# A change to a kernel

A Trainium2 kernel in raw Bass. Each change is traced through the code before it is run; then its result is given, and at the end why.

## The inputs

From the reference program:

~~~python
D_MODEL = 1024
BATCH = 1
SEQ = 256
DEPTH = 1
GRID_W = 64
CTX_LEN = 256
RET_HEADS = 8
RET_QK_DIM = 64
RET_V_DIM = 128
RET_QK_WIDTH = RET_HEADS * RET_QK_DIM
RET_V_WIDTH = RET_HEADS * RET_V_DIM
CHUNK = 128
ROPE_BASE = 10000.0
FOURIER_GROUPS = 4
FOURIER_GROUP_DIM = 128
FOURIER_WIDTH = FOURIER_GROUPS * FOURIER_GROUP_DIM
Q_OFF = 0
K_OFF = Q_OFF + RET_QK_WIDTH
V_OFF = K_OFF + RET_QK_WIDTH
G_OFF = V_OFF + RET_V_WIDTH
F_OFF = G_OFF + RET_V_WIDTH
IN_COLS = F_OFF + FOURIER_WIDTH
N_BRANCHES = 2
FFN_DIM = 2816
CONV_W = 3
N_MOD = 6
EPS = 1e-6
CHUNK_2 = 64
RMS_EPS = 1e-6
RW_HEADS = 8
RW_HEAD_DIM = 64
RW_WIDTH = RW_HEADS * RW_HEAD_DIM
RW_DECAY_LORA = 64
RW_AAA_LORA = 64
RW_GATE_LORA = 128
RW_GN_EPS = 64e-5
ML_HEADS = 4
ML_HEAD_DIM = 128
ML_WIDTH = ML_HEADS * ML_HEAD_DIM
ML_CONV = 4
ML_NORM_EPS = 1e-5
N_BRANCH = 2
PEER_HEADS = 8
PEER_KEYS = 128
PEER_EXPERTS = PEER_KEYS * PEER_KEYS
PEER_QDIM = 256
PEER_HALF = PEER_QDIM // 2
PEER_TOPK = 16
def setup_inputs(seed=0):
    out = dict(first_inputs(seed))
    for name, value in second_inputs(seed + 1).items():
        if name != "x":
            out[name + "_2"] = value
    return out
def setup_inputs(seed=0):
    import zlib
    import numpy as np
    out = dict(_drawn_inputs(seed))
    spreads = {}
    factors = {'b_mod': 2.731,
     'b_branch_gate': 36.556,
     'conv_b': 6.423,
     'norm1_g_2': 2.767,
     'rw_a0_2': 3.164,
     'rw_k_k_2': 64.0,
     'rw_k_a_2': 4.749,
     'rw_gn_w_2': 41.584,
     'rw_gn_b_2': 41.92,
     'ml_conv_q_b_2': 59.304,
     'ml_conv_k_b_2': 63.312,
     'ml_b_i_2': 64.0,
     'ml_norm_w_2': 39.84,
     'gate_b_2': 7.488,
     'norm2_g_2': 25.536,
     'final_g_2': 7.718}
    for name, (base, spread) in spreads.items():
        noise = np.random.default_rng([zlib.crc32(name.encode()), seed]).standard_normal(out[name].shape)
        drawn = base * np.exp(spread * noise) if base else spread * noise
        out[name] = __import__('jax').numpy.asarray(drawn.astype(out[name].dtype))
    for name, factor in factors.items():
        out[name] = (out[name] * factor).astype(out[name].dtype)
    return out
~~~

## The kernel

This version passes the check below. Parts that the changes do not touch are left out, as marked.

~~~python
from contextlib import ExitStack
import numpy as np
import concourse.bass as bass
from concourse import mybir
P = 128
D = 1024
KD = D // P
# ... lines 8 to 15 stand in the diff
ALU = mybir.AluOpType
ACT = mybir.ActivationFunctionType
AX = mybir.AxisListType.X
EXP_HALF = float(np.exp(-0.5))
PAGES = [("mod", 8), ("q", 2), ("k", 2), ("v", 4), ("g", 4), ("f", 2), ("bg", 8), ("ro", 4), ("fo", 2),
         ("wo", 4), ("up", 22), ("dn", 11), ("lora", 1), ("rkv", 6), ("mqk", 4), ("mv", 2), ("mo", 2),
         ("gt", 8), ("pm", 2), ("pr", 2), ("w2", 4), ("wq", 8), ("early", EARLY // 2), ("first", (EARLY - 2) // 2),
         ("peer", 129 - EARLY)]
PAGE = {}
NPAGES = 0
for _name, _n in PAGES:
    PAGE[_name] = NPAGES
    NPAGES += _n
# ... lines 29 to 31 left out
NWHOLE = PAGE["first"] - WHOLE0
def piece_no(p):
    return 2 * (p - SPLIT0) if p < WHOLE0 else 2 * (p - SPLIT0 - NWHOLE)
TURNS = [("q", 2), ("k", 4), ("v", 8), ("g", 4), ("f", 2), ("bg", 8), ("ro", 4), ("fo", 4), ("wo", 4), ("up", 22),
         ("dn", 4), ("lora", 1), ("rkv", 6), ("mqk", 4), ("mv", 2), ("mo", 2), ("if", 1), ("gt", 8), ("pm", 4),
         ("pr", 4), ("w2", 4), ("wq", 8), ("peer", 128)]
TURN = {}
_t = 0
for _name, _n in TURNS:
    TURN[_name] = _t
# ... lines 42 to 63 left out
PCONST = [("ident", 128), ("ones", 128), ("bones", 128), ("iota", 128)]
CP, NP_ = widths(PCONST)
SEMS = """acc_free0 acc_free1 x_in mod_used lo_ready fin_out out_dma c_silu stat1 mod2_step mod2_mm w_if_ready const1_in
 decay_exp decay_m ffn_ready gelu_done gated gated_hi x_new mqk_pad bon_in w_exp rk_ready const2_in gram_sb
 p1_mm mt_ready places place_no placed hi_ready g_mm selt_sb piece_used acc_ready hn_mm hn_sq hn_sqmm
# ... lines 69 to 72 left out
 key_mm selt_ready selt_mm oh_ready row_hot g_sb a_ready experts_done ach hn_cs hn_ln hn_root xfin c_in cols_in
 lg_ready root1 hraw h_hi wctx_arg wctx w_q part_hi decay_arg conv_mid conv_u mqk_conv lf_abs lf_ln mqk_taps
 m_arg m_exp zs_ready kk_root scan_done g_arg g_exp row_square fg_in fin_sq fin_root dch h_new part_in up_chain
 a_chain ret_ready mg_ready y_ready mod2_in0 mod2_in1""".split()
def build(nc, t, out):
    with ExitStack() as ctx:
        S = {n: ctx.enter_context(nc.semaphore(n)) for n in dict.fromkeys(SEMS)}
        loaded = [ctx.enter_context(nc.semaphore(f"page_loaded{i}")) for i in range(RING)]
        acc_free = [S["acc_free0"], S["acc_free1"]]
        B0 = 16512
        SPARE = (SCRATCH + 128 - B0) // 4
# ... lines 84 to 86 left out
        early = place("early", SPARE, [EARLY, L])
# ... lines 88 to 92 left out
        ring = place("ring", 38912, [RING, 2, 8, P])
        piece = place("piece", 45056, [2, 3, 8, P], F32R)
# ... lines 95 to 98 left out
        ps = ctx.enter_context(nc.psum_tensor("ps", [P, 8, 512], F32))
# ... lines 100 to 104 left out
        ident = pc[:, 0:128]
        ones = pc[:, 128:256]
        bones = pc[:, 256:384]
        iota = pc[:, 384:512]
        def c1(name, r=None, **kw):
            v = at(4096 + C1[name][0], C1[name][1])
            return v.rearrange(r, **kw) if r else v
        def c2(name, r=None, **kw):
            v = at(28672 + C2[name][0], C2[name][1])
            return v.rearrange(r, **kw) if r else v
        def w3(off, a, b=L):
            return arena[:, off:off + a * b].rearrange("p (a b) -> p a b", a=a)
        def pair(name, hi, lo, a):
# ... lines 118 to 124 stand in the diff
        mg_r = pair("mg", 22016, 25088, 8)
        ffn_r = pair("ffn", 0, 10752, 22)
        y_r = pair("y", 10752, 12800, 4)
        ym_r = pair("ym", 36864, 37888, 4)
        mg2_r = pair("mg2", 4096, 6144, 8)
        xctx = w3(0, 8)
        sq1 = at(8704, 4096).rearrange("p (k n) -> p k n", k=8)
        gates = w3(8704, 16)
        sg = w3(12800, 8)
        v_tok = w3(14848, 2, 1024)
        qraw = w3(16896, 8)
        qk = w3(18944, 8)
        kc_tok = w3(20992, 2, 512)
# ... lines 138 to 207 left out
        topi = at(12800, 512).rearrange("p (t g n) -> p t g n", t=2, g=16)
        topf = at(13312, 512).rearrange("p (t g n) -> p t g n", t=2, g=16)
        cand = at(13824, 448).rearrange("p (s t n) -> p s t n", s=2, t=2)
        best = at(17920, 256).rearrange("p (t g n) -> p t g n", t=2, g=8)
        posi = at(18176, 256).rearrange("p (t g n) -> p t g n", t=2, g=8)
        place_i = at(18432, 64).rearrange("p (c t n) -> p c t n", c=2, t=2).bitcast(U32)
        place_w = at(18624, 64).rearrange("p (c t n) -> p c t n", c=2, t=2)
        place_eq = [at(off, 1024).rearrange("p (a k j) -> p a k j", a=4, k=16) for off in (19456, 20480)]
        place_f = [at(off, 64).rearrange("p (c t n) -> p c t n", c=2, t=2) for off in (18496, 18560)]
        eqb = at(19456, 2048)
        selv = at(21504, 768).rearrange("p (t c n) -> p t c n", t=2, c=3)
        gsm = at(22272, 64)
        subk = at(28672, 2048).rearrange("p (g n) -> p g n", g=16)
# ... lines 221 to 227 stand in the diff
        gelu_t = at(0, 512, late).rearrange("p (b n) -> p b n", b=2)
        a_r = late_r[:, 768:1792].rearrange("p (c b n) -> p c b n", c=2, b=2)
        fin = at(0, 2048)
        mod = small[:, 0:96].rearrange("p (m c) -> p m c", c=2)
        csil = small[:, 96:112].rearrange("p (k c) -> p k c", c=2)
        gain = small[:, 112:128].rearrange("p (k c) -> p k c", c=2)
        lgpair = small[:, 128:136]
        lgrow = small[:, 136:152]
        wctx = small[:, 152:184].rearrange("p (t n) -> p t n", t=2)
        gain2 = small[:, 184:192]
        wend = small[:, 192:208].rearrange("p (j c) -> p j c", j=4)
        ucol = small[:, 208:216]
        ar2 = at(21024, 2048).rearrange("p (m a n) -> p m a n", m=8, a=2)
# ... lines 241 to 249 left out
        def _(sp):
            def page(p, i=0):
                sp.dma_start(ring[:, p % RING], t["stream"][p + RING * i]).then_inc(loaded[p % RING], 16)
# ... lines 253 to 257 left out
            for p in range(RING, SPLIT0 + RING):
                sp.wait_ge(S["mod_used"], p - RING + 1)
                page(p)
            def pages_split(p0, n, done):
                rounds = n // RING
                with sp.Fori(0, rounds) as i:
                    for u in range(RING):
                        sp.wait_ge(S["lo_ready"], 2 * RING * i + (done + 2 * u + 2))
                        page(p0 + u, i)
                for u in range(RING * rounds, n):
                    sp.wait_ge(S["lo_ready"], done + 2 * u + 2)
                    page(p0 + u)
            pages_split(SPLIT0 + RING, WHOLE0 - SPLIT0, 0)
            for n in range(NWHOLE):
                T = TURN["wq"] + n if n < 8 else TURN["peer"] + 2 * (n - 8) + 1
                sp.wait_ge(acc_free[T % 2], T // 2 + 1)
                page(WHOLE0 + RING + n)
            pages_split(PAGE["first"] + RING, NPAGES - PAGE["first"] - RING, 2 * (WHOLE0 - SPLIT0))
# ... lines 276 to 280 left out
        def _(pool):
# ... lines 282 to 296 left out
            def gated_page(u, i=0):
# ... lines 298 to 301 left out
                pool.wait_ge(acc_free[T % 2], T // 2 + 1 + LOOP // 2 * i)
                g.tensor_tensor(v, ga[:, b, :], v, ALU.mult).then_inc(S["gated"], 1)
                pool.wait_ge(S["gated_hi"], n + 1)
                hi, lo = (ffn_r[q][:, bass.ds(n, 1), :].rearrange("p a n -> p (a n)") for q in range(2))
                g.tensor_tensor(lo, v, hi.bitcast(F32), ALU.subtract).then_inc(S["ffn_ready"], 1)
            with pool.Fori(0, 3) as i:
# ... lines 308 to 326 left out
                    g.tensor_tensor(mt[:, 4 * gr:4 * gr + 4, :], gram[:, 4 * gr:4 * gr + 4, 0, :], m,
                                    ALU.mult).then_inc(S["mt_ready"], 1)
            def number(hh):
                pool.wait_ge(S["places"], hh + 1)
                e = place_eq[hh % 2]
                for c in range(2):
                    g.tensor_tensor(e[:, 2 * c:2 * c + 2], e[:, 2 * c:2 * c + 2],
                                    topf[:, :, 2 * hh + c, :].unsqueeze(2).to_broadcast([P, 2, 16, 16]),
                                    ALU.mult).then_inc(S["place_no"], 1)
                steps = 5 * hh + 2
                for m in (8, 4, 2):
                    pool.wait_ge(S["place_no"], steps)
                    g.tensor_tensor(e[:, :, :, 0:m], e[:, :, :, 0:m], e[:, :, :, m:2 * m], ALU.add).then_inc(S["place_no"], 1)
# ... lines 340 to 345 stand in the diff
                return piece_no(p)
            def three(o, a, b, start, stop, skip=False):
                m = mm(o, a[1], b[0], start=start, stop=False, skip_group_check=skip)
                mm(o, a[0], b[0], start=False, stop=False, skip_group_check=skip)
                mm(o, a[0], b[1], start=False, stop=stop, skip_group_check=skip)
                return m, mm_last[0]
            mm_last = [None]
            def mm(*args, **kw):
                mm_last[0] = nc.tensor.matmul(*args, **kw)
                return mm_last[0]
            def part(c, k):
                return piece[:, 0, c % 3, k, :], piece[:, 1, c % 3, k, :]
            def piece_in(c, i=0):
                pe.wait_ge(S["lo_ready"], c + 1 + 2 * LOOP * i)
            def turn(T, i=0):
                v = T // 2 + LOOP // 2 * i
                if not (isinstance(v, int) and v <= 0):
                    pe.wait_ge(acc_free[T % 2], v)
            def wide(p, T, rhs, ctx):
                turn(T)
                if ctx:
                    turn(T + 1)
                for s in range(2):
                    c = piece_of(p) + s
                    piece_in(c)
                    w = [piece[:, q, c % 3].rearrange("p k m -> p (k m)").rearrange("p (k m) -> p k m", k=4) for q in range(2)]
                    for b, lhs in enumerate((h, hctx_r)[:1 + ctx]):
                        for e in range(2):
                            half = slice(e * P, (e + 1) * P)
                            for kk in range(4):
# ... lines 376 to 380 left out
                                first, last = three(ps[:, (T + b) % 2, e * L:(e + 1) * L], a, m_, k == 0 and e == 0, k == 7,
                                                    True)
                                if b == 0 and e == 0 and kk == 0:
                                    first.then_inc(S["piece_used"], 1)
                        if s == 1:
                            last.then_inc(S["acc_ready"], 1)
# ... lines 387 to 389 left out
            def fm_piece(c, o, rhs, i=0, ready=None):
                piece_in(c, i)
                for k in range(8):
                    if ready:
                        tile_in(k, *ready)
                    first, last = three(o, part(c, k), (rhs[0][:, k, :], rhs[1][:, k, :]), k == 0, k == 7)
                    if k == 0:
                        first.then_inc(S["piece_used"], 1)
                return last
            def fm_page(p, T, rhs, i=0, ready=None):
                turn(T, i)
# ... lines 401 to 403 left out
                last.then_inc(S["acc_ready"], 1)
            def whole(p, s, o, ready=None):
                if s == 0:
                    pe.wait_ge(loaded[p % RING], 16 * (p // RING + 1))
                for k in range(8):
                    if ready:
                        tile_in(k, *ready)
                    m = mm(o, ring[:, p % RING, s, k, :], h_full[:, k, :], start=k == 0, stop=k == 7)
                return m
            def fm_pages(name, n, rhs, ready=None):
                rounds = n // LOOP if n >= 2 * LOOP else 0
                if rounds:
                    with pe.Fori(0, rounds) as i:
# ... lines 417 to 420 left out
            def packed(name, T, K, rhs, ready, tiles=8, units=None):
                for n in units or range(tiles * K):
# ... lines 423 to 425 left out
                    if tile % 2 == 0 and k == 0:
                        turn(T + tile // 2)
                    if ready and tile == 0:
                        tile_in(k, *ready)
                    first, last = three(ps[:, (T + tile // 2) % 2, (tile % 2) * L:(tile % 2 + 1) * L], part(c, n % 8),
                                        (rhs[0][:, k, :], rhs[1][:, k, :]), k == 0, k == K - 1)
                    if n % 8 == 0:
                        first.then_inc(S["piece_used"], 1)
                    if tile % 2 == 1 and k == K - 1:
                        last.then_inc(S["acc_ready"], 1)
# ... lines 436 to 457 left out
            for g in range(4):
                for q in range(2):
                    p = 2 * g + q
                    pe.wait_ge(loaded[p % RING], 16 * (p // RING + 1))
                    for k in range(4):
                        m = mm(ps[0:2, 4 + g, :], csil[:, 4 * q + k, :], ring[:, p % RING, k // 2, 4 * (k % 2):4 * (k % 2) + 4, :],
# ... lines 464 to 582 left out
            turn(T)
# ... lines 584 to 586 left out
            m.then_inc(S["acc_ready"], 1)
# ... lines 588 to 762 left out
            def key_scores(n):
                T = TURN["wq"] + n
                pe.wait_ge(acc_free[T % 2], T // 2 + 1)
                if n >= 2:
                    pe.wait_ge(S["key_sb"], n - 1)
                for e in range(4):
                    m = mm(ps[:, 6 + n % 2, e * P:(e + 1) * P], qP[:, 2 * n + e % 2, (e // 2) * P:(e // 2 + 1) * P],
                           subk[:, 2 * n + e % 2, :], start=True, stop=True)
                m.then_inc(S["key_mm"], 1)
            for n in range(8):
                T = TURN["wq"] + n
                turn(T)
                for s in range(2):
                    m = whole(PAGE["wq"] + n, s, ps[:, T % 2, s * L:(s + 1) * L], ("hraw", 32) if n + s == 0 else None)
                m.then_inc(S["acc_ready"], 1)
# ... lines 778 to 793 stand in the diff
                pe.wait_ge(S["selt_ready"], tt + 1)
                pe.wait_ge(S["placed"], 8)
# ... lines 796 to 822 stand in the diff
                fm_piece(c, ps[:, (T0 + e) % 2, 0:L], h, i).then_inc(S["acc_ready"], 1)
            def down(e, c, i=0):
                piece_in(c, i)
                pe.wait_ge(S["a_ready"], e + 1 + LOOP * i)
                for tt in range(2):
                    tok = slice(tt * P, (tt + 1) * P)
                    for half in range(2):
                        o = ps[:, 2 + 2 * tt + half, :]
                        a = a_r[:, 0, e % 2, tok], a_r[:, 1, e % 2, tok]
                        v = [piece[:, q, c % 3, 4 * half:4 * half + 4, :] for q in range(2)]
                        end = isinstance(i, int) and e == P - 1
                        f = mm(o, a[1], v[0], start=False, stop=False, skip_group_check=True)
                        if tt == 0 and half == 0:
                            f.then_inc(S["piece_used"], 1)
# ... lines 837 to 840 left out
            pe.wait_ge(S["g_sb"], L // 4)
            pe.wait_ge(S["h_new"], 24)
            for e in range(EARLY - 2):
                down(e, C0 + e)
            with pe.Fori(0, (P - EARLY) // LOOP) as i:
                for u in range(LOOP):
                    down(EARLY - 2 + u, C1 + 2 * u, i)
                    up(EARLY + u, C1 + 2 * u + 1, i)
            down(P - 2, C1 + 2 * (P - EARLY))
            down(P - 1, C1 + 2 * (P - EARLY) + 1)
        @block.scalar
        def _(act):
            A = nc.scalar.activation
            steps = [0]
            def ac(ins):
                steps[0] += 1
                ins.then_inc(S["ach"], 1)
                act.wait_ge(S["ach"], steps[0])
            def split(p, i=0):
                for s in range(2):
                    c = piece_no(p) + s
                    if s == 0:
                        act.wait_ge(loaded[p % RING], 16 * (p // RING + 1 + LOOP // RING * i))
                    if c >= 2 or not isinstance(i, int):
                        act.wait_ge(S["piece_used"], c - 1 + 2 * LOOP * i)
                    A(piece[:, 0, c % 3], ring[:, p % RING, s], ACT.Copy).then_inc(S["hi_ready"], 1)
            def stage(name, n, epilogue=None):
                rounds = n // LOOP if n >= 2 * LOOP else 0
                if rounds:
                    for u in range(LOOP):
                        split(PAGE[name] + u + 1)
                        epilogue(u, 0)
                    with act.Fori(1, rounds) as i:
                        for u in range(LOOP):
                            split(PAGE[name] + u + 1, i)
                            epilogue(u, i)
                for u in range(LOOP * rounds, n):
                    if PAGE[name] + u + 1 != WHOLE0:
                        split(PAGE[name] + u + 1)
                    if epilogue:
                        epilogue(u, 0)
            def evac(T, dst, func=ACT.Copy, src=slice(0, 512), i=0, per=0, **kw):
                act.wait_ge(S["acc_ready"], T + 1 + 2 * per * i)
                A(dst, ps[:, T % 2, src], func, **kw).then_inc(acc_free[T % 2], 1)
            def head_norm(src, sqb, pairs, base, banks, n, eps, between=None):
                for q in range(pairs):
                    act.wait_ge(S["hn_cs"], base + q + 1)
                    A(sqb[:, 2 * q:2 * q + 2, :], src[:, 2 * q:2 * q + 2, :], ACT.Square).then_inc(S["hn_sq"], 1)
# ... lines 889 to 891 left out
                for q in range(pairs):
                    act.wait_ge(S["hn_sqmm"], base + q + 1)
                    A(sqb[:, 2 * q:2 * q + 2, :], ps[:, banks[q], :].rearrange("p (a n) -> p a n", a=2), ACT.Ln,
                      scale=1.0 / n, bias=eps).then_inc(S["hn_ln"], 1)
                for q in range(pairs):
                    act.wait_ge(S["hn_ln"], base + q + 1)
                    A(sqb[:, 2 * q:2 * q + 2, :], sqb[:, 2 * q:2 * q + 2, :], ACT.Exp, scale=-0.5).then_inc(S["hn_root"], 1)
            def x_squares(u, name=None):
                if name:
                    T = TURN[name] + u
                    act.wait_ge(acc_free[T % 2], T // 2 + 1)
                else:
                    act.wait_ge(S["xfin"], 2 * u + 2)
                A(sq[:, 2 * u:2 * u + 2, :], xres[:, 2 * u:2 * u + 2, :], ACT.Square).then_inc(S["xs_sq"], 1)
            def x_norm(n):
                nc.scalar.preload_act_table_set("natural_log_exp_and_others")
                act.wait_ge(S["xs_mm"], n + 1)
                ac(A(rs, ps[:, 2, 0:L], ACT.Ln, scale=1.0 / D, bias=eps6))
                A(rs, rs, ACT.Exp, scale=-0.5).then_inc(S["xs_root"], 1)
# ... lines 911 to 916 left out
            A(sq1[:, :, 0:L], xres[:], ACT.Square).then_inc(S["sq1"], 1)
            A(sq1[:, :, L:], xctx, ACT.Square).then_inc(S["sq1"], 1)
# ... lines 919 to 923 left out
            ac(A(rs1, ps[:, 3, :], ACT.Ln, scale=1.0 / D, bias=eps6))
            A(rs1, rs1, ACT.Exp, scale=-0.5).then_inc(S["root1"], 1)
            split(SPLIT0)
            for n in range(16):
                c, k = n // 8, n % 8
                act.wait_ge(S["hraw"], n + 1)
                A((h, hctx_r)[c][0][:, k, :], (h_tmp, xctx)[c][:, k, :], ACT.Identity,
                  bias=mod[:, k, c:c + 1]).then_inc(S["h_hi"], 1)
# ... lines 932 to 940 left out
            for n in range(8):
                A(qdec[:, n, :], c1("pos_q")[:, (n // 4) * L:(n // 4 + 1) * L], ACT.Exp,
                  scale=lgpair[:, n:n + 1]).then_inc(S["w_q"], 1)
# ... lines 944 to 949 left out
            def sigmoids(name, dst, bias):
                def page(u, i=0):
                    T = TURN[name] + u
                    act.wait_ge(S["acc_ready"], T + 1)
                    for s in range(2):
                        m = 2 * u + s
                        a = A(dst[:, m, :], ps[:, T % 2, s * L:(s + 1) * L], ACT.Sigmoid, bias=col(bias, m))
                    a.then_inc(acc_free[T % 2], 1)
# ... lines 958 to 963 left out
            def bg_page(u):
                split(PAGE["bg"] + u + 1)
                bg_sigmoids(u)
            split(PAGE["bg"] + 1)
# ... lines 968 to 991 left out
            split(PAGE["ro"])
# ... lines 993 to 1002 left out
            for k in range(8):
                act.wait_ge(S["hraw"], 16 + k + 1)
                A(h[0][:, k, :], sq[:, k, :], ACT.Identity, bias=mod[:, 24 + k, 0:1]).then_inc(S["h_hi"], 1)
            def gated_part(u, i):
                act.wait_ge(S["gated"], LOOP * i + (u + 1))
                A(ffn_r[0][:, bass.ds(LOOP * i + u, 1), :].rearrange("p a n -> p (a n)"), uav[:, 2 * (u % 2) + 1, :],
                  ACT.Copy).then_inc(S["gated_hi"], 1)
            def conv_page(u, i):
                T, b = TURN["up"] + u, u % 2
                n = LOOP * i + u
                act.wait_ge(S["acc_ready"], T + 1 + LOOP * i)
                act.wait_ge(S["ffn_ready"], n + 1)
                c0 = COL["conv"][0]
                for s in range(2):
                    a = A(uav[:, 2 * b + s, :], ps[:, T % 2, s * L:(s + 1) * L], ACT.Identity,
                          scale=cols[:, bass.ds(8 * LOOP * i + (c0 + 8 * u + 4 * s + 1), 1)],
                          bias=cols[:, bass.ds(8 * LOOP * i + (c0 + 8 * u + 4 * s + 3), 1)])
                a.then_inc(S["conv_mid"], 1)
                if not (isinstance(i, int) and u == 0):
# ... lines 1022 to 1044 left out
            act.wait_ge(S["acc_ready"], T + 1)
            A(m_rows[0:4, 0, :], ps[0:4, T % 2, 0:L], ACT.Identity, bias=col("if_b", 0)[0:4])
            A(m_rows[0:4, 1, :], ps[32:36, T % 2, 0:L], ACT.Identity, bias=col("if_b", 1)[32:36]).then_inc(acc_free[T % 2], 1)
            gt_sigmoids = sigmoids("gt", gates2, "gate_b")
            def gate_page(u):
                split(PAGE["gt"] + u + 1)
# ... lines 1051 to 1054 left out
            for n in range(8):
                A(mqk[:, n, :], mqk_raw[:, n, 3:259], ACT.Identity, scale=cols[:, cq + 5 * n + 3:cq + 5 * n + 4],
                  bias=cols[:, cq + 5 * n + 4:cq + 5 * n + 5]).then_inc(S["mqk_conv"], 1)
            act.wait_ge(S["lf_abs"], 1)
            ac(A(m_rows[0:4, 2, :], m_rows[0:4, 2, :], ACT.Exp, scale=-1.0))
            A(m_rows[0:4, 2, :], m_rows[0:4, 2, :], ACT.Ln, bias=1.0).then_inc(S["lf_ln"], 1)
# ... lines 1061 to 1072 left out
            for n in range(4):
                act.wait_ge(S["m_arg"], n + 1)
                A(m_e[:, n % 2, :], m_e[:, n % 2, :], ACT.Exp, scale=-1.0).then_inc(S["m_exp"], 1)
# ... lines 1076 to 1081 left out
            for q in range(6):
                act.wait_ge(S["lora_mm"], q + 1)
                for e in range(2):
                    m = (2 * q + e) % 4
                    src = ps[:, 2 + q, e * L:(e + 1) * L]
                    if q < 2:
                        a = A(lw[:, m, :], src, ACT.Sigmoid, bias=col("w0", m))
                    elif q < 4:
                        a = A(aT[:, m, :], src, ACT.Sigmoid, bias=col("a0", m))
# ... lines 1091 to 1097 left out
            A(winv, cum, ACT.Exp, scale=-1.0).then_inc(S["w_exp"], 1)
            A(wprev, wprev, ACT.Exp).then_inc(S["w_exp"], 1)
            for q in range(2):
# ... lines 1101 to 1103 left out
                A(half, half, ACT.Exp, scale=-0.5).then_inc(S["kk_root"], 1)
# ... lines 1105 to 1126 left out
            head_norm(yT, rw_tmp, 2, 6, (4, 5), 64, eps_gn, lambda: split(PAGE["pm"] + 1))
            split(PAGE["pr"])
# ... lines 1129 to 1133 left out
            x_squares(3, "w2")
            x_norm(3)
            for k in range(8):
                act.wait_ge(S["hraw"], 32 + k + 1)
                A(h[0][:, k, :], h_full[:, k, :], ACT.Copy).then_inc(S["h_hi"], 1)
            def key_evac(n):
                act.wait_ge(S["key_mm"], n + 1)
                A(s_sb[:, :, 2 * n:2 * n + 2, :].rearrange("p t g n -> p t (g n)"),
                  ps[:, 6 + n % 2, :].rearrange("p (t n) -> p t n", t=2), ACT.Copy).then_inc(S["key_sb"], 1)
            for u in range(8):
                evac(TURN["wq"] + u, qP[:, 2 * u:2 * u + 2, :])
                if u >= 1:
                    key_evac(u - 1)
# ... lines 1147 to 1198 stand in the diff
            with act.Fori(0, (P - EARLY) // LOOP) as i:
                for u in range(LOOP):
                    split(PAGE["peer"] + 1 + u, i)
                    gelu(EARLY + u, i)
            act.wait_ge(S["a_ready"], P)
            act.dma_start(fgrow, t["fg"]).then_inc(S["fg_in"], 16)
            act.wait_ge(S["experts_done"], 1)
            for tt in range(2):
                A(at(1024 * tt, 1024).rearrange("p (a n) -> p a n", a=2), ps[:, 2 + 2 * tt:4 + 2 * tt, :], ACT.Square,
                  accum_out=fstat[:, tt:tt + 1]).then_inc(S["fin_sq"], 1)
            for tt in range(2):
                act.wait_ge(S["fin_sq"], tt + 1)
                A(fstat[:, 2 + tt:3 + tt], fstat[:, tt:tt + 1], ACT.Sqrt, scale=1.0 / D, bias=eps6).then_inc(S["fin_root"], 1)
        @block.vector
        def _(dve):
            V = nc.vector
            TT, STT, TS = V.tensor_tensor, V.scalar_tensor_tensor, V.tensor_scalar
            steps = [0]
            def dv(ins):
                steps[0] += 1
                ins.then_inc(S["dch"], 1)
                dve.wait_ge(S["dch"], steps[0])
            def split(p, i=0):
                for s in range(2):
                    c = piece_no(p) + s
                    dve.wait_ge(S["hi_ready"], c + 1 + 2 * LOOP * i)
                    TT(piece[:, 1, c % 3], ring[:, p % RING, s], piece[:, 0, c % 3].bitcast(F32),
                       ALU.subtract).then_inc(S["lo_ready"], 1)
            def stage(name, n, epilogue=None):
                rounds = n // LOOP if n >= 2 * LOOP else 0
                if rounds:
                    with dve.Fori(0, rounds) as i:
                        for u in range(LOOP):
                            split(PAGE[name] + u + 1, i)
                            if epilogue:
                                epilogue(u, i)
                for u in range(LOOP * rounds, n):
                    if PAGE[name] + u + 1 != WHOLE0:
                        split(PAGE[name] + u + 1)
# ... lines 1238 to 1248 left out
            def turn_read(T):
                dve.wait_ge(acc_free[T % 2], T // 2 + 1)
            def head_norm(src, sqb, pairs, base, banks, n, between=None, done=None):
# ... lines 1252 to 1258 left out
                for q in range(pairs):
# ... lines 1260 to 1262 left out
                    if done:
                        ins.then_inc(S[done], 1)
                if not done:
# ... lines 1266 to 1284 left out
            split(SPLIT0)
# ... lines 1286 to 1327 left out
            for q in range(4):
                if q == 3:
                    split(PAGE["bg"] + 1)
# ... lines 1331 to 1353 left out
            def bg_page(u):
                split(PAGE["bg"] + u + 1)
# ... lines 1356 to 1383 left out
            split(PAGE["ro"])
            lo_part(4, oT, o_r, "ret_ready")
            def merge_pages(names, pages, first_gate, gate, dst):
                def page_of(b, name):
                    def page(u_, i):
                        turns = 4 // pages[b]
                        for u in range(turns * u_, turns * (u_ + 1)):
                            T = TURN[name] + u
                            dve.wait_ge(S["acc_ready"], T + 1)
# ... lines 1393 to 1395 left out
                            if b == 0:
                                TT(d2, v, g2, ALU.mult).then_inc(acc_free[T % 2], 1)
                            else:
                                TT(g2, v, g2, ALU.mult).then_inc(acc_free[T % 2], 1)
                                dve.wait_ge(acc_free[T % 2], T // 2 + 1)
# ... lines 1401 to 1407 left out
            def residual(name, gate=None):
                def add(u, i=0):
                    T = TURN[name] + u
                    dve.wait_ge(S["acc_ready"], T + 1)
# ... lines 1412 to 1419 left out
                    ins.then_inc(acc_free[T % 2], 1)
# ... lines 1421 to 1425 left out
                dve.wait_ge(acc_free[T % 2], T // 2 + 1)
                dve.wait_ge(acc_free[(T - 1) % 2], (T - 1) // 2 + 1)
# ... lines 1428 to 1431 left out
            def conv_page(u, i):
# ... lines 1433 to 1436 left out
                for s in range(2):
                    x, y = ps[:, T % 2, s * L:(s + 1) * L], uav[:, 2 * b + s, :]
                    STT(y[:, 1:], x[:, :L - 1], cols[:, bass.ds(8 * LOOP * i + (c0 + 4 * s), 1)], y[:, 1:], ALU.mult,
                        ALU.add).then_inc(S["up_chain"], 1)
                    dve.wait_ge(S["up_chain"], 2 * n + (s + 1))
                    ins = STT(y[:, :L - 1], x[:, 1:], cols[:, bass.ds(8 * LOOP * i + (c0 + 4 * s + 2), 1)], y[:, :L - 1],
                              ALU.mult, ALU.add)
                    ins.then_inc(S["conv_u"] if s == 0 else acc_free[T % 2], 1)
# ... lines 1445 to 1469 left out
            def gate_page(u):
                split(PAGE["gt"] + u + 1)
# ... lines 1472 to 1617 left out
            def pm_between():
                split(PAGE["pm"] + 1)
# ... lines 1620 to 1628 left out
            split(PAGE["pr"])
# ... lines 1630 to 1634 left out
            x_norm(3, h_full, col("norm2_g", 0, 8))
            def dn(ins):
                steps[0] += 1
                ins.then_inc(S["dch"], 1)
                return steps[0]
            def after(step):
                dve.wait_ge(S["dch"], step)
            def first(v, x):
# ... lines 1643 to 1679 left out
            def equal(hh):
# ... lines 1681 to 1683 left out
                TT(place_eq[hh % 2], iota[:, 0:16].unsqueeze(1).unsqueeze(1).to_broadcast([P, 4, 16, 16]),
                   place_f[hh % 2].rearrange("p c t n -> p (c t) n").unsqueeze(3).to_broadcast([P, 4, 16, 16]),
                   ALU.is_equal).then_inc(S["places"], 1)
            def gather(hh):
                dve.wait_ge(S["place_no"], 5 * hh + 5)
                e = place_eq[hh % 2].rearrange("p (c t) k j -> p c t k j", c=2)
                TT(selv[:, :, 0:2, 16 * hh:16 * hh + 16].rearrange("p t c k -> p c t k"), e[:, :, :, :, 0], e[:, :, :, :, 1],
                   ALU.add).then_inc(S["placed"], 1)
            def rows_of(hh):
                both = [(tt, 2 * hh + c) for tt in range(2) for c in range(2)]
                return [[a[:, tt, g_, :] for tt, g_ in both] for a in (s_sb, topv, topi)]
            def head_first(hh, n):
                if hh < 8:
                    if n == 0:
                        dve.wait_ge(S["key_sb"], hh + 1)
                        heads[hh] = []
                    srcs, vals, _ = rows_of(hh)
                    heads[hh].append(first(vals[n], srcs[n]))
            def select(hh):
                srcs, vals, idxs = rows_of(hh)
# ... lines 1704 to 1711 stand in the diff
                pairs = dn(TT(cd[:, :, 64:112].rearrange("p t (a b) -> p t a b", a=12),
                              u[:, :, 4:16].unsqueeze(3).to_broadcast([P, 2, 12, 4]),
                              v[:, :, 0:4].unsqueeze(2).to_broadcast([P, 2, 12, 4]), ALU.add))
                after(pairs)
                srcs = [cd[:, tt] for tt in range(2)]
                vals, idxs = ([a[:, tt, hh, :] for tt in range(2)] for a in (best, posi))
# ... lines 1718 to 1723 stand in the diff
                           ALU.subtract).then_inc(S["g_arg"], 1)
                shifts(hh)
                head_first(hh + 1, 0)
                rank(hh)
                head_first(hh + 1, 1)
                widen(hh)
                head_first(hh + 1, 2)
                start(hh)
                head_first(hh + 1, 3)
                column(hh)
                equal(hh)
            def gates_of(tt):
                return selv[:, tt, 2, :].rearrange("p (h k) -> p h k", h=8)
# ... lines 1737 to 1748 left out
            after(last)
            last = dn(TT(e[:, :, :, 0:8], e[:, :, :, 0:8], e[:, :, :, 8:16], ALU.add))
            after(sums)
            sums = dn(V.reciprocal(gsm[:, 0:16], gsm[:, 0:16]))
            after(last)
            last = dn(TT(e[:, :, :, 0:4], e[:, :, :, 0:4], e[:, :, :, 4:8], ALU.add))
            after(sums)
            for tt in range(2):
                gv = gates_of(tt)
                TT(gv, gv, gsm[:, 8 * tt:8 * tt + 8].unsqueeze(2).to_broadcast([P, 8, 16]), ALU.mult).then_inc(S["selt_ready"], 1)
            after(last)
            last = dn(TT(e[:, :, :, 0:2], e[:, :, :, 0:2], e[:, :, :, 2:4], ALU.add))
            after(last)
# ... lines 1762 to 1768 stand in the diff
                        dve.wait_ge(S["g_mm"], 8 * i + (b - 3))
                    if b % 4 == 0:
                        TT(row_hot[b // 2], iota.unsqueeze(1).to_broadcast([P, 4, P]),
                           selT[:, 0, bass.ds(16 * i + 2 * b, 4)].unsqueeze(2).to_broadcast([P, 4, P]), ALU.is_equal)
                    for e in range(2):
                        ins = TS(col_hot[b % 4][e], iota, selT[:, 1, bass.ds(16 * i + (2 * b + e), 1)],
                                 selT[:, 2, bass.ds(16 * i + (2 * b + e), 1)], ALU.is_equal, ALU.mult)
                    ins.then_inc(S["oh_ready"], 1)
            dve.wait_ge(S["selt_sb"], 2)
# ... lines 1778 to 1783 stand in the diff
                b = e % 2
                dve.wait_ge(acc_free[T % 2], T // 2 + 1 + LOOP // 2 * i)
                a_t = gelu_t[:, b, :]
                TT(a_t, ready, G[:, :, bass.ds(LOOP * i + e, 1)].rearrange("p n a -> p (n a)"),
                   ALU.mult).then_inc(S["a_chain"], 1)
                dve.wait_ge(S["a_chain"], 2 * e + 1 + 2 * LOOP * i)
                V.tensor_copy(a_r[:, 0, b, :], a_t).then_inc(S["a_chain"], 1)
                dve.wait_ge(S["a_chain"], 2 * e + 2 + 2 * LOOP * i)
                TT(a_r[:, 1, b, :], a_t, a_r[:, 0, b, :].bitcast(F32), ALU.subtract).then_inc(S["a_ready"], 1)
            def early_gate(e):
                if e >= 2:
                    dve.wait_ge(S["piece_used"], piece_no(PAGE["first"]) + e)
                gate(e, 0, early[:, e, :])
            early_gate(0)
            early_gate(1)
            for e in range(2, EARLY, 2):
                split(PAGE["first"] + e // 2)
                early_gate(e)
                early_gate(e + 1)
            with dve.Fori(0, (P - EARLY) // LOOP) as i:
                for u in range(LOOP):
                    split(PAGE["peer"] + 1 + u, i)
                    gate(EARLY + u, i, gelu_t[:, (EARLY + u) % 2, :])
# ... lines 1807 to 1813 left out
def lay_out(x):
# ... lines 1815 to 1842 left out
    blocks = list(u[:EARLY]) + list(v[:EARLY - 2])
    for e in range(EARLY, P):
# ... lines 1845 to 1885 left out
    scale = 1.0 / np.sqrt(P * L)
# ... lines 1887 to 1891 left out
    k1 = {"cosq": cos / 8, "sinq": sin / 8, "cosk": cos, "sink": sin, "dist_f": np.maximum(dist, 0),
          "dist_b": np.maximum(-dist, 0), "mask12": 1 + (dist == 0),
          "dft_d": np.concatenate([np.cos(dn), np.sin(dn)], axis=1) * scale, "dft_l": dft_l,
# ... lines 1895 to 1904 left out
    kp = {"ident": np.eye(P), "ones": np.ones((P, P)), "bones": same, "iota": np.broadcast_to(q[None], (P, P))}
    def pack(vals, table):
        return np.concatenate([np.asarray(vals[n], np.float32).reshape(P, -1) for n, _ in table], axis=1)
    both = np.stack([f["x"][0], f["ctx"][0]])
# ... lines 1909 to 1915 left out
def kernel(**inputs):
# ... lines 1917 to 1919 left out
    nc = _bacc.Bacc("TRN2", target_bir_lowering=False, num_devices=1, dynamic_dma_scratch_size=SCRATCH)
# ... lines 1921 to 1929 left out
~~~

## The check

Each version is built for the chip and then run in the instruction-level simulator with its race detector on. The run must end, and the outputs must be finite and agree with the reference within bounds. A version can fail by a data race, a semaphore race, a deadlock, NaN or inf, wrong values, a read of memory that it has not written, or a refusal by the build. The simulator fills memory that was never written with NaN and refuses most reads of bytes that still belong to an earlier tile. The race detector takes semaphore waits and drains, with what follows from them, as order. Queue order serves between TensorE's matmuls and transposes, except in the row-tile case below; on another engine it does not order a compute instruction's write after an earlier compute instruction's read, whatever the distance. It also counts as data races, when nothing orders them, two engines on one PSUM bank and 32-partition quadrant, reads included; two matmuls from different row tiles of one tiling mode into one bank and quadrant; and two Pool instructions in which different Q7 cores both read or both write the same 16 partitions, the cores being counted from each operand's start partition. A wait on an engine's compute instruction covers its earlier compute instructions. Most reads of SBUF or PSUM bytes last written under another tensor's name are refused, padding included.

## Change 1, to the kernel above

~~~diff
--- before.py
+++ after.py
@@ -8,8 +8,9 @@
 L = 256
 RING = 3
 LOOP = 6
-EARLY = 8
-SCRATCH = 4096
+EARLY = 14
+CHOICE = 10
+SCRATCH = 1024
 F32 = mybir.dt.float32
 F32R = mybir.dt.float32r
 U32 = mybir.dt.uint32
@@ -118,7 +119,7 @@
             return place(name + "_hi", hi, [a, L], F32R), place(name + "_lo", lo, [a, L], F32R)
         h = h_r[:, 0], h_r[:, 1]
         h_tmp = w3(12800, 8)
-        h_full = w3(0, 8)
+        h_full = w3(30720, 8)
         hctx_r = pair("hctx", 2048, 25088, 8)
         o_r = pair("o", 29184, 18944, 8)
         z_r = pair("z", 17920, 20992, 4)
@@ -221,7 +222,7 @@
         G = arena[:, 0:32768].rearrange("p (n e) -> p n e", e=128)
         selT = at(0, 768, late).rearrange("p (c n) -> p c n", c=3)
         row_hot = [v.rearrange("p (n e) -> p n e", n=4) for v in (at(768, 512, late), at(1280, 512, late), row_more, small)]
-        gate_banks = (6, 7, 0, 1)
+        gate_banks = (6, 7, 0)
         col_hot = [v.rearrange("p (n e) -> p n e", n=2) for v in (at(1792, 256, late), cols[:, 0:256],
                                                                   pc[:, 0:256])]
         col_hot = [[v[:, 0], v[:, 1]] for v in col_hot] + [[cols[:, 256:384], pc[:, 256:384]]]
@@ -340,6 +341,13 @@
                     steps += 1
             for hh in range(7):
                 number(hh)
+            first = PAGE["first"]
+            for s in range(2):
+                c = piece_no(first) + s
+                if s == 0:
+                    pool.wait_ge(loaded[first % RING], 16 * (first // RING + 1))
+                pool.wait_ge(S["piece_used"], c - 1 - s)
+                g.tensor_copy(piece[:, 0, c % 3], ring[:, first % RING, s]).then_inc(S["hi_ready"], 1)
         @block.tensor
         def _(pe):
             def piece_of(p):
@@ -778,16 +786,16 @@
                 if n >= 1:
                     key_scores(n - 1)
             key_scores(7)
-            def early_up(e):
-                T = TURN["peer"] + e
-                turn(T)
-                whole(PAGE["early"] + e // 2, e % 2, ps[:, T % 2, 0:L]).then_inc(S["acc_ready"], 1)
             for n in range(4):
                 for k in range(4):
                     m = mm(ps[:, 2 + n, k * P:(k + 1) * P], xres[:, 4 * (n % 2) + k, (n // 2) * P:(n // 2 + 1) * P], ident,
                            start=k == 0, stop=False, skip_group_check=True)
             m.then_inc(S["x_in_psum"], 1)
-            for e in range(EARLY - 1):
+            def early_up(e):
+                T = TURN["peer"] + e
+                turn(T)
+                whole(PAGE["early"] + e // 2, e % 2, ps[:, T % 2, 0:L]).then_inc(S["acc_ready"], 1)
+            for e in range(CHOICE - 1):
                 early_up(e)
             pe.wait_ge(S["key_sb"], 8)
             for tt in range(2):
@@ -796,27 +804,39 @@
                 for c in range(3):
                     m = nc.tensor.transpose(ps[:, 6 + tt, c * P:(c + 1) * P], selv[:, tt, c, :], ident)
                 m.then_inc(S["selt_mm"], 1)
-            early_up(EARLY - 1)
-            def scatter(i):
-                for b in range(8):
-                    n = 4 * i + b // 2
-                    pe.wait_ge(S["oh_ready"], 2 * n + (b % 2 + 1))
-                    if b % 2 == 0:
-                        if b % 4 == 2:
-                            pe.wait_ge(S["row_hot"], 2 * i + (b // 4 + 1))
-                        if not isinstance(i, int):
-                            pe.wait_ge(S["g_sb"], 4 * i + (b // 2 - 3))
+            early_up(CHOICE - 1)
+            def scatter(q):
+                for b in range(2):
+                    pe.wait_ge(S["oh_ready"], 2 * q + b + 1)
+                    if b == 0:
+                        if q % 2 == 1:
+                            pe.wait_ge(S["row_hot"], q // 2 + 1)
+                        if q >= 3:
+                            pe.wait_ge(S["g_sb"], q - 2)
                     for e in range(2):
-                        c = 2 * (b % 2) + e
-                        m = mm(ps[:, gate_banks[b // 2], c * P:(c + 1) * P], row_hot[b // 2][:, c, :], col_hot[b % 4][e],
-                               start=True, stop=True)
+                        c = 2 * b + e
+                        m = mm(ps[:, gate_banks[q % 3], c * P:(c + 1) * P], row_hot[q % 4][:, c, :],
+                               col_hot[2 * (q % 2) + b][e], start=True, stop=True)
                     m.then_inc(S["g_mm"], 1)
+            def early_step(n):
+                e, k = CHOICE + n // 8, n % 8
+                T, p = TURN["peer"] + e, PAGE["early"] + e // 2
+                if k == 0:
+                    turn(T)
+                    pe.wait_ge(loaded[p % RING], 16 * (p // RING + 1))
+                m = mm(ps[:, 1, (T % 2) * L:(T % 2 + 1) * L], ring[:, p % RING, e % 2, k, :], h_full[:, k, :], start=k == 0,
+                       stop=k == 7)
+                if k == 7:
+                    m.then_inc(S["acc_ready"], 1)
             pe.wait_ge(S["selt_sb"], 2)
-            turn(TURN["peer"] + EARLY)
-            turn(TURN["peer"] + EARLY + 1)
-            scatter(0)
-            with pe.Fori(1, L // 16) as i:
-                scatter(i)
+            turn(TURN["peer"] + CHOICE)
+            turn(TURN["peer"] + CHOICE + 1)
+            steps = 0
+            for q in range(L // 4):
+                scatter(q)
+                if 3 <= q and steps < 8 * (EARLY - CHOICE) and steps <= (q - 3) * 8 * (EARLY - CHOICE) // 56:
+                    early_step(steps)
+                    steps += 1
             C0, C1, T0 = piece_of(PAGE["first"]), piece_of(PAGE["peer"]), TURN["peer"]
             def up(e, c, i=0):
                 turn(T0 + e, i)
@@ -1147,52 +1167,56 @@
             key_evac(7)
             def early_gelu(e):
                 evac(TURN["peer"] + e, early[:, e, :], ACT.Gelu, slice(0, L))
-            for e in range(5):
+            for e in range(CHOICE - 2):
                 early_gelu(e)
-            split(PAGE["first"])
             for tt in range(2):
                 act.wait_ge(S["g_arg"], tt + 1)
                 A(selv[:, tt, 2, :], selv[:, tt, 2, :], ACT.Exp).then_inc(S["g_exp"], 1)
-            for e in range(5, EARLY - 1):
-                early_gelu(e)
+            early_gelu(CHOICE - 2)
             act.wait_ge(S["x_in_psum"], 1)
             for tt in range(2):
                 act.wait_ge(S["selt_mm"], tt + 1)
                 A(selT[:, :, tt * P:(tt + 1) * P], ps[:, 6 + tt, 0:384].rearrange("p (a n) -> p a n", a=3),
                   ACT.Copy).then_inc(S["selt_sb"], 1)
-            early_gelu(EARLY - 1)
-            def gates_out(i, b):
-                act.wait_ge(S["g_mm"], 8 * i + (2 * b + 2))
-                A(G[:, bass.ds(16 * i + 4 * b, 4), :], ps[:, gate_banks[b % 4], :].rearrange("p (a n) -> p a n", a=4),
+            early_gelu(CHOICE - 1)
+            def gates_out(q):
+                act.wait_ge(S["g_mm"], 2 * q + 2)
+                A(G[:, 4 * q:4 * q + 4, :], ps[:, gate_banks[q % 3], :].rearrange("p (a n) -> p a n", a=4),
                   ACT.Copy).then_inc(S["g_sb"], 1)
-            def rows(i):
-                for b in range(4):
-                    r, done = row_hot[b], 2 * i + (b // 2 + 1)
-                    if b % 2 == 1:
-                        if not isinstance(i, int):
-                            act.wait_ge(S["g_mm"], 8 * i + (2 * b - 6))
-                        for e in range(4):
-                            a = A(r[:, e, :], iota, ACT.Square, scale=-1.0,
-                                  bias=selT[:, 0, bass.ds(16 * i + (4 * b + e), 1)])
-                        a.then_inc(S["row_square"], 1)
-                    if b % 2 == 0 and not isinstance(i, int) or b >= 2:
-                        gates_out(i, b - 2)
-                    if b % 2 == 1:
-                        act.wait_ge(S["row_square"], done)
-                        A(r, r, ACT.Relu, scale=-1.0, bias=1.0).then_inc(S["row_hot"], 1)
-                        if b == 1 and not isinstance(i, int):
-                            gates_out(i, b - 2)
+            def rows(q):
+                r = row_hot[q % 4]
+                if q >= 4:
+                    act.wait_ge(S["g_mm"], 2 * q - 6)
+                for e in range(4):
+                    a = A(r[:, e, :], iota, ACT.Square, scale=-1.0, bias=selT[:, 0, 4 * q + e:4 * q + e + 1])
+                a.then_inc(S["row_square"], 1)
+            def rows_end(q):
+                act.wait_ge(S["row_square"], q // 2 + 1)
+                A(row_hot[q % 4], row_hot[q % 4], ACT.Relu, scale=-1.0, bias=1.0).then_inc(S["row_hot"], 1)
             act.wait_ge(S["selt_sb"], 2)
-            rows(0)
-            with act.Fori(1, L // 16) as i:
-                rows(i)
-            gates_out(L // 16 - 1, 2)
-            gates_out(L // 16 - 1, 3)
+            late_e = CHOICE
+            for q in range(L // 4):
+                if q % 2 == 1:
+                    rows(q)
+                if q >= 2 and q % 4 != 1:
+                    gates_out(q - 2)
+                if q % 2 == 1:
+                    rows_end(q)
+                if q >= 2 and q % 4 == 1:
+                    gates_out(q - 2)
+                if late_e < EARLY and q == 6 + 14 * (late_e - CHOICE + 1):
+                    T = TURN["peer"] + late_e
+                    act.wait_ge(S["acc_ready"], T + 1)
+                    A(early[:, late_e, :], ps[:, 1, (T % 2) * L:(T % 2 + 1) * L], ACT.Gelu).then_inc(acc_free[T % 2], 1)
+                    late_e += 1
+            gates_out(L // 4 - 2)
+            gates_out(L // 4 - 1)
             def gelu(e, i=0):
                 T = TURN["peer"] + e
                 act.wait_ge(S["acc_ready"], T + 1 + LOOP * i)
                 act.wait_ge(S["a_ready"], LOOP * i + (e - 1))
                 A(gelu_t[:, e % 2, :], ps[:, T % 2, 0:L], ACT.Gelu).then_inc(acc_free[T % 2], 1)
+            act.wait_ge(S["hi_ready"], piece_no(PAGE["first"]) + 2)
             for u in range(1, (EARLY - 2) // 2):
                 split(PAGE["first"] + u)
             split(PAGE["peer"])
@@ -1704,8 +1728,6 @@
                 first_places(srcs, vals, idxs, heads[hh])
                 ready = seconds(srcs, vals, taken(srcs, vals))
                 second_places(srcs, vals, idxs, ready)
-                if hh:
-                    gather(hh - 1)
                 cd, u, v = cand[:, hh % 2], topv[:, :, 2 * hh, :], topv[:, :, 2 * hh + 1, :]
                 TT(cd[:, :, 0:64].rearrange("p t (a b) -> p t a b", a=4), u[:, :, 0:4].unsqueeze(3).to_broadcast([P, 2, 4, 16]),
                    v.unsqueeze(2).to_broadcast([P, 2, 4, 16]), ALU.add)
@@ -1718,6 +1740,8 @@
                 first_places(srcs, vals, idxs, [first(v, x) for v, x in zip(vals, srcs)])
                 ready = seconds(srcs, vals, taken(srcs, vals))
                 found[hh] = second_places(srcs, vals, idxs, ready)
+                if hh:
+                    gather(hh - 1)
                 if hh == 7:
                     for tt in range(2):
                         TT(gates_of(tt), best[:, tt], best[:, tt, :, 0:1].to_broadcast([P, 8, 16]),
@@ -1762,7 +1786,6 @@
             e = e.rearrange("p (c t) k j -> p c t k j", c=2)
             TT(selv[:, :, 0:2, 112:128].rearrange("p t c k -> p c t k"), e[:, :, :, :, 0], e[:, :, :, :, 1],
                ALU.add).then_inc(S["placed"], 1)
-            split(PAGE["first"])
             def onehots(i):
                 for b in range(8):
                     if not (isinstance(i, int) and b < 4):
@@ -1778,6 +1801,7 @@
             onehots(0)
             with dve.Fori(1, L // 16) as i:
                 onehots(i)
+            split(PAGE["first"])
             dve.wait_ge(S["g_sb"], L // 4)
             def gate(e, i, ready):
                 T = TURN["peer"] + e
~~~

### Trace

1. Hunks in order.
- Constants: `EARLY` 8→14, `CHOICE = 10`, `SCRATCH` 4096→1024. This touches `PAGES`, `SPARE` and `early`.
- `h_full` moves from word 0 to 30720.
- `gate_banks` drops bank 1.
- Pool gains two copies into `piece[:, 0]` (`loaded`, `piece_used`, `hi_ready`).
- PE: `early_up` runs 10 times, `scatter(q)` is unrolled, and `early_step` writes bank 1.
- ACT: gelus are regrouped, `split(PAGE["first"])` goes, `rows`/`gates_out` run per q, late gelus read bank 1, a `hi_ready` wait is added.
- DVE: `gather(hh - 1)` moves later, and `split(PAGE["first"])` moves behind `onehots`.

2. Constants. Pages before "early" sum to 8+2+2+4+4+2+8+4+2+4+22+11+1+6+4+2+2+8+2+2+4+8 = 112. So early is 112..118, first is 119..124, and peer has 115 pages. `NWHOLE` = 8+7 = 15. `(P - EARLY) // LOOP` = 114/6 = 19 exactly.
`SPARE` = (1024+128−16512)//4 = −3840 words, against −3072 before. `early` takes 14×256 = 3584 words, ending at −256. It fits below word 0, with 256 words over; the old layout had 1024 over, and lines 84 to 92, which may place more there, are left out.

3. `h_full` occupies words 30720..32767, which is G rows 240..255 (128 words a row). `subk` ends at 28672+2048 = 30720, so it is adjacent and not overlapped. `gates_out(q)` writes rows 4q..4q+3, so q = 60..63 overwrite `h_full`. Are PE's reads finished by then? Steps 4 and 5 give the timing.

4. `early_step` schedule. The condition is `steps <= (q - 3) * 32 // 56`, one step per q at most. Step s runs at q = 3+⌈7s/4⌉: s=0 at 3, 1 at 5, 7 at 16, 8 at 17, 15 at 30, 16 at 31, 23 at 44, 24 at 45, 31 at 58. All 32 steps are issued. Groups e=10..13 end at q = 16, 30, 44, 58.
ACT's late gelus come at q = 6+14·1 = 20, then 34, 48, 62.

5. Back to step 3. `gates_out(60)` waits `g_mm` ≥ 122, posted by `scatter(60)`, which PE issues after step 31 at q=58. The Trainium skill, "TensorE: Matmul & The Clock Gate", states that matmuls start and end in program order. The reads of `h_full` are therefore complete, and the overlap is safe.

6. Bank 1. `TURN["peer"]` = 2+4+8+4+2+8+4+4+4+22+4+1+6+4+2+2+1+8+4+4+4+8 = 110. Then e=10 is T=120, columns 0:256; e=11 is T=121, columns 256:512; e=12 is T=122, columns 0:256; e=13 is T=123, columns 256:512. All four lie in `ps[:, 1]`, on 128 partitions.
Values: groups run one after another, and `start=k == 0` clears bits only. The finished half keeps its data, so the sums are right.

7. Are ACT's reads of bank 1 ordered with PE's writes? The gelu of e=10 stands at ACT's q=20: `act.wait_ge(S["acc_ready"], T + 1)` = 121, then `A(early[:, late_e, :], ps[:, 1, 0:256], ACT.Gelu)`. That wait covers PE up to step 7 (q=16).
Group e=11 writes `ps[:, 1, 256:512]` at steps 8..15, q = 17, 19, 21, 23, 24, 26, 28, 30.
- Its only turn wait is at k=0: `turn(121)` asks `acc_free[1]` ≥ 60, which the gelu of e=9 (T=119, 119//2+1 = 60) supplies. It says nothing about e=10.
- ACT before the gelu: its q=20 trip runs `gates_out(18)`, waiting `g_mm` ≥ 38, that is `scatter(18)`. This covers step 8 (q=17). Step 9, issued after `scatter(19)`, is not covered.
- PE before step 9: `scatter(19)` waits `row_hot` ≥ 10 (`rows_end(19)`), `g_sb` ≥ 17 (`gates_out(16)`) and `oh_ready` ≥ 40. All ACT instructions named there precede the gelu, and DVE's `onehots` waits on `g_mm` only.
- Step 10 follows `scatter(21)`, which waits `row_hot` ≥ 11. `rows_end(21)` comes after the gelu on ACT, and a wait covers earlier instructions, so step 10 onward is ordered.
Step 9 stands alone: a PE write to bank 1 with no order, either way, against an ACT read of bank 1. The columns differ, but the Trainium skill, "PSUM — Partial Sum Buffer", states that a different address in the same bank and quadrant still collides, and the check counts it as a data race.

8. The later gelus. For e=11 at q=34, ACT is covered to `scatter(32)`; step 17 runs at 3+⌈29.75⌉ = 33, after `scatter(33)`, and writes columns 0:256 unordered. For e=12 at q=48, step 25 runs at 3+⌈43.75⌉ = 47, the same gap. For e=13 at q=62 PE has no step left, and `up(14)` uses bank 0. The conflict occurs three times.

9. Gate banks. `scatter(q)` reuses bank `q % 3` after `g_sb` ≥ q−2, which is `gates_out(q - 3)`, the last reader of that bank. At q=3 it needs `gates_out(0)`, done at ACT's q=2 after `g_mm` ≥ 2; at q=63 it needs 61. Bank 0 is first written at q=2, after `turn(120)` = `acc_free[0]` ≥ 60, the gelu of e=8. Step 0 finds bank 1 free through `turn(121)`. `rows(q)` waits `g_mm` ≥ 2q−6, the end of `scatter(q - 4)`, the last reader of `row_hot[q % 4]`. No gap here.

10. Deadlock in the loop? `turn(122)` at q=31 needs `acc_free[0]` ≥ 61 (gelu at ACT q=20); `turn(123)` at q=45 needs `acc_free[1]` ≥ 61 (q=34). Each gelu comes four trips after its group ends. Pages: SP's trip n loads `WHOLE0`+3+n, with `WHOLE0` = 104. Page 117 is n=10, T = 115; page 118 is n=11, T = 117. Both depend on gelus before the scatter, so nothing circles.

11. Pool's copies. Page 119 is n=12, T = 110+8+1 = 119, so it loads after the gelu of e=9. Pool then waits `loaded[2]` ≥ 16·40. Operands are SBUF with equal start partitions. With c0 = `piece_no(first)`, both copies wait `piece_used` ≥ c0−1. Copy c0+1 fills the slot of piece c0−2; count c0−1 marks that piece's first matmul only, while ACT's `split` would ask c0. The `loaded` wait closes this: page 119 follows the gelu of e=9, which follows PE's later matmuls.
The two increments of `hi_ready` come from consecutive Pool instructions on the same cores; DVE waits c0+1 then c0+2, and ACT waits c0+2 before its own increments. Whether the float32r destination is accepted on GpSimd, the Trainium skill does not say. All of this precedes or parallels the loop without a shown fault.

12. `gather(hh - 1)` still waits `place_no` ≥ 5(hh−1)+5 and still precedes `equal(hh + 1)`, which rewrites that `place_eq`; the waits in `equal` are in lines left out. ACT's exp on `g_arg` now follows gelu e=7; PE's `early_up(8)` needs only the gelu of e=6, so it is not held.

13. Weighing. The missing order between `early_step(9)` and the gelu of e=10 on bank 1 is in the wait graph, so it holds on every schedule, and it repeats at steps 17 and 25. A build refusal over the smaller scratch or Pool's float32r copy would come earlier but rests on nothing printed. The run is expected to stop with a PSUM bank race at the first late gelu.

Verdict before the run: it fails with a data race (chance of passing: 5 in 100).

### Result

The version failed with a data race.

~~~text
PsumBankConflict: PSUM bank conflict (core 0): PE WRITE(ps) and the earlier Activation READ(ps) both use PSUM bank 1, partitions 0-31, and nothing orders them: the earlier instruction is Activation instruction #683 and engine PE is only synchronized with Activation instructions through #681.
Prior Instruction I-9150 : ACT Activation wait:S[acc_ready]>=121 out=[dt.float32@early_50_set+2560:[[3584, 128], [1, 256]]] in=[dt.float32@ps_set+512:[[4096, 128], [1, 256]], 0, 1, 0] func=ActivationFunctionType.Gelu  update:S[acc_free0]++1
Current Instruction I-6709 :  PE Matmult out=[dt.float32@ps_set+768:[[4096, 128], [1, 256]]] in=[dt.float32@arena_49_set+30976:[[32768, 128], [1, 256]], dt.float32@ring_56_set+1152:[[6144, 128], [1, 128]]] start_tensor_calc=False stop_tensor_calc=False tile_size=(128, 128) tile_position=(0, 0) 
~~~

## Trying a fix

Step 7 found it: Activation #683 is the gelu of e=10 (`acc_ready` >= 121), and the PE write at `ps` offset 768 belongs to group e=11. The repair must order second steps 9, 17 and 25 after the previous group's gelu; a wait at k=0 would deadlock.

~~~diff
--- before.py
+++ after.py
@@ -825,4 +825,6 @@
                     turn(T)
                     pe.wait_ge(loaded[p % RING], 16 * (p // RING + 1))
+                if k == 1 and e > CHOICE:
+                    turn(T + 1)
                 m = mm(ps[:, 1, (T % 2) * L:(T % 2 + 1) * L], ring[:, p % RING, e % 2, k, :], h_full[:, k, :], start=k == 0,
                        stop=k == 7)
~~~

`turn(T + 1)` asks for `acc_free[0]` 61, `acc_free[1]` 61 and `acc_free[0]` 62, the gelus of e=10, 11, 12. Those need only `scatter(18)`, `scatter(32)` and `scatter(46)`, issued before the new waits, so no cycle forms. The same `g_mm` waits cover steps 8, 16 and 24, which run first. The remaining risk is a hidden fault later, in Pool's copies, the page hand-over or the unprinted layout. Chance of passing: 85 in 100.

The patched version passed the check.

The run bears out that the missing order was the only fault the check finds; the patched version was not run on a chip. The patch cures it: each second step waits for the gelu of the other half, and the first step was already covered. It gives up some overlap, since PE, taking its queue in order, also holds `scatter(20)`, `scatter(34)` and `scatter(48)` behind those gelus. All three repeats share the one line, so none is left to mend.

## Why change 1 failed

Two engines on one PSUM bank and quadrant need order even on disjoint columns; the rule is the check's and that of the Trainium skill, "PSUM — Partial Sum Buffer". Before the change `early_up` wrote `ps[:, T % 2, 0:L]`, so `turn(T)`, the wait for T−2, guarded the whole bank. A chip is harmed when the two accesses overlap in time: that page reports a collision error and wrong reads.

The trace in hindsight. Step 7 decided it, naming the exact pair the message reports. The repeats in step 8, `early_step(17)` and `early_step(25)`, recount correctly; no message shows them, and the patched version orders them with the same line. The doubts over the smaller `SCRATCH` and Pool's float32r copy are settled for the build, which accepted both, and the patched version keeps them; chip behaviour is not run. Step 2 (`NWHOLE`, room beside `early`), steps 10 and 11 (`WHOLE0` = 104) and step 12 (waits in `equal`) rested on left-out lines.

To carry over. When two accumulators that alternated between PSUM banks are packed into halves of one bank, check that every matmul of a group is ordered against the read of the other half, since a wait for the same half's last reader no longer guards the bank. Check also that the added wait does not point at a read that itself depends on later PE work.
